# A change to a kernel

A Trainium2 kernel in raw Bass. Each change is traced through the code before it is run; then its result is given, and at the end why.

## The inputs

From the reference program:

~~~python
D_MODEL = 1024
BATCH = 1
SEQ = 512
DEPTH = 2
DEC_BATCH = 8
DEC_SEQ = 1
PAST_LEN = 1024
PAGE_SIZE = 128
N_MIXERS = 2
N_CONV_LAYERS = (DEPTH + 1) // 2
N_ATTN_LAYERS = DEPTH // 2
SC_WIDTH = 3
GROUPS = ((128, 1), (512, 4), (2048, 16))
N_GROUPS = len(GROUPS)
H_SLOT = 8
HEAD_DIM = 64
ATTN_WIDTH = H_SLOT * HEAD_DIM
QKV_WIDTH = N_GROUPS * 3 * ATTN_WIDTH
N_BUCKETS = 32
MAX_DISTANCE = 2048
QB = 128
D_FF = 2816
FFN_CONV_WIDTH = 3
EPS = 1e-6
SCALE = HEAD_DIM ** -0.5
NEG = -1e30
kernel_name = 'hybrid_shortconv_dilated_swa_convffn_step'
_drawn_inputs = setup_inputs
def setup_inputs(seed: int = 0) -> dict:
    key = jax.random.key(seed)
    ks = jax.random.split(key, 24)
    def nrm(k, shape, scale):
        return scale * jax.random.normal(k, shape, jnp.float32)
    buf = [min(win, PAST_LEN) for win, _ in GROUPS]
    return {
        'x_prompt': nrm(ks[0], (BATCH, SEQ, D_MODEL), 1.0),
        'x_sample': nrm(ks[1], (DEC_BATCH, DEC_SEQ, D_MODEL), 1.0),
        'state_sc_conv': nrm(ks[2], (N_CONV_LAYERS, DEC_BATCH, SC_WIDTH - 1, D_MODEL), 1.0),
        'cache_kv_d1': nrm(ks[3], (N_ATTN_LAYERS, DEC_BATCH, buf[0], 2, H_SLOT, HEAD_DIM), 1.0),
        'cache_kv_d4': nrm(ks[4], (N_ATTN_LAYERS, DEC_BATCH, buf[1], 2, H_SLOT, HEAD_DIM), 1.0),
        'cache_kv_d16': nrm(ks[5], (N_ATTN_LAYERS, DEC_BATCH, buf[2], 2, H_SLOT, HEAD_DIM), 1.0),
        'state_ffn_conv': nrm(ks[6], (DEPTH, DEC_BATCH, FFN_CONV_WIDTH - 1, D_FF), 1.0),
        'norm_mix': 1.0 + nrm(ks[7], (DEPTH, D_MODEL), 0.02),
        'norm_ffn': 1.0 + nrm(ks[8], (DEPTH, D_MODEL), 0.02),
        'sc_w_in': nrm(ks[9], (N_CONV_LAYERS, D_MODEL, 3 * D_MODEL), D_MODEL ** -0.5),
        'sc_conv_w': nrm(ks[10], (N_CONV_LAYERS, SC_WIDTH, D_MODEL), SC_WIDTH ** -0.5),
        'sc_w_out': nrm(ks[11], (N_CONV_LAYERS, D_MODEL, D_MODEL), D_MODEL ** -0.5),
        'attn_w_qkv': nrm(ks[12], (N_ATTN_LAYERS, D_MODEL, QKV_WIDTH), D_MODEL ** -0.5),
        'attn_q_norm': 1.0 + nrm(ks[13], (N_ATTN_LAYERS, HEAD_DIM), 0.02),
        'attn_k_norm': 1.0 + nrm(ks[14], (N_ATTN_LAYERS, HEAD_DIM), 0.02),
        'attn_w_out': nrm(ks[15], (N_ATTN_LAYERS, ATTN_WIDTH, D_MODEL), ATTN_WIDTH ** -0.5),
        'rel_bias': nrm(ks[16], (N_BUCKETS, N_GROUPS * H_SLOT), 0.5),
        'ffn_w_gate': nrm(ks[17], (DEPTH, D_MODEL, D_FF), D_MODEL ** -0.5),
        'ffn_w_up': nrm(ks[18], (DEPTH, D_MODEL, D_FF), D_MODEL ** -0.5),
        'ffn_conv_w': nrm(ks[19], (DEPTH, FFN_CONV_WIDTH, D_FF), FFN_CONV_WIDTH ** -0.5),
        'ffn_conv_b': nrm(ks[20], (DEPTH, D_FF), 0.02),
        'ffn_w_down': nrm(ks[21], (DEPTH, D_FF, D_MODEL), D_FF ** -0.5),
    }
def setup_inputs(seed=0):
    import zlib
    import numpy as np
    out = dict(_drawn_inputs(seed))
    spreads = {}
    factors = {'attn_q_norm': 8.0, 'attn_k_norm': 4.128, 'ffn_conv_b': 5.049}
    for name, (base, spread) in spreads.items():
        noise = np.random.default_rng([zlib.crc32(name.encode()), seed]).standard_normal(out[name].shape)
        drawn = base * np.exp(spread * noise) if base else spread * noise
        out[name] = __import__('jax').numpy.asarray(drawn.astype(out[name].dtype))
    for name, factor in factors.items():
        out[name] = (out[name] * factor).astype(out[name].dtype)
    return out
~~~

## The kernel

This version passes the check below. Parts that the changes do not touch are left out, as marked.

~~~python
import math
from contextlib import ExitStack
import numpy as np
import concourse.bass as bass
from concourse import mybir
F32 = mybir.dt.float32
F32R = mybir.dt.float32r
ALU = mybir.AluOpType
ACT = mybir.ActivationFunctionType
AX_X = mybir.AxisListType.X
P = 128
D = 1024
# ... lines 13 to 15 left out
HALF = 260
# ... lines 17 to 21 left out
DH = 64
AW = H * DH
# ... lines 24 to 37 left out
SCALE = DH ** -0.5
# ... lines 39 to 91 left out
        self.eng, self.sem, self.base = eng, sem, 0
        self.it, self.per, self.local = 0, 0, 0
    def begin(self, it=0, per=0):
        self.it, self.per, self.local = it, per, 0
# ... lines 96 to 102 left out
def build(nc, x_prompt, x_sample, state_sc, cache1, cache4, cache16, state_ffn, norm_mix, norm_ffn, sc_w_in,
# ... lines 104 to 112 left out
    with ExitStack() as ctx:
        def sb(name, shape, dt=F32):
            return ctx.enter_context(nc.sbuf_tensor(name, shape, dt))
        def sem(name):
            return ctx.enter_context(nc.semaphore(name))
# ... lines 118 to 130 left out
        sq = sv[:, 0:2 * HALF].rearrange("p (h n) -> p h n", h=2)
# ... lines 132 to 137 left out
        newh_tok = sb("newh_tok", [P, 4 * P])
        ident = sb("ident", [P, P])
        rms_ones = sb("rms_ones", [P, P])
        head_ones = sb("head_ones", [P, P])
        gq = sb("gq", [P, 2])
        small = sb("small", [P, 8])
        ACTB = 2 * FK * 2 * HALF
        with ExitStack() as same:
            yh_r = same.enter_context(nc.sbuf_tensor("yh", [P, FK, 2, HALF], F32R))[:]
            yl_r = same.enter_context(nc.sbuf_tensor("yl", [P, FK, 2, HALF], F32R))[:]
        big = sb("big", [P, ACTB])
        yh = yh_r.bitcast(F32)
        NYT = NP_
        pos = [NYT * 2 * HALF]
        def attn(cols):
            o = pos[0]
            if o < FK * 2 * HALF < o + cols:
                o = (FK + NYT) * 2 * HALF
            pos[0] = o + cols
            assert pos[0] <= ACTB, pos[0]
            return big[:, o:o + cols]
        TT = SEQ + NS
        qka = attn(2 * 6 * SEQ).rearrange("p (u t n) -> p u t n", u=2, t=6)
        qk_t = attn(2 * TT).rearrange("p (t n) -> p t n", t=2)
        inv = attn(2 * TT).rearrange("p (t n) -> p t n", t=2)
        v_t = attn(2 * SEQ).rearrange("p (t n) -> p t n", t=2)
        pos[0] = (FK + NYT) * 2 * HALF
        kv_tok = attn(2 * NG * 4 * 2 * P).rearrange("p (u g t k d) -> p u g t k d", u=2, g=NG, t=4, k=2)
        tb = attn(2 * TBW).rearrange("p (j n) -> p j n", j=2)
        lg = attn(6 * P)
        pr = attn(6 * P)
        o32 = t1
        skv = sb("skv", [P, 3, NS, P])
        samp = sb("samp", [P, 3 * NG, NS])
        row_q = sb("row_q", [NG * NS, P])
        row_kv = sb("row_kv", [2 * NG * NS, P])
        rb = sb("rb", [NB + 1, NG * H])
        acc = ctx.enter_context(nc.psum_tensor("acc", [P, 2, 2, 512], F32))
        M = ctx.enter_context(nc.psum_tensor("M", [P, 2, 512], F32))
        N = ctx.enter_context(nc.psum_tensor("N", [P, 2, 512], F32))
        chunk_loaded = [sem(f"chunk_loaded{s}") for s in range(4)]
        hi_done = sem("hi_done")
        split_done = sem("split_done")
        chunk_used = sem("chunk_used")
        acc_free = sem("acc_free")
        dve_chain = sem("dve_chain")
        act_chain = sem("act_chain")
        x_in = [sem(f"x_in{i}") for i in range(2)]
        xs_arrived = sem("xs_arrived")
        gain_rows_in = sem("gain_rows_in")
        rows_in = sem("rows_in")
        gains_in = sem("gains_in")
        rb_in = sem("rb_in")
        pool_set = sem("pool_set")
        setup_t = sem("setup_t")
        params_ready = sem("params_ready")
        gain_ready = sem("gain_ready")
        xt_ready = sem("xt_ready")
        x_ready = sem("x_ready")
        h_ready = sem("h_ready")
        sq_ready = sem("sq_ready")
        hl_ready = sem("hl_ready")
        ssq_ready = sem("ssq_ready")
        ms_ready = sem("ms_ready")
        r_ready = sem("r_ready")
        u_ready = sem("u_ready")
        c0_ready = sem("c0_ready")
        rows_kept = sem("rows_kept")
        conv_done = sem("conv_done")
        silu_ready = sem("silu_ready")
        y_ready = sem("y_ready")
        yh_ready = sem("yh_ready")
        yl_ready = sem("yl_ready")
        rows_t = sem("rows_t")
        rows_tok = sem("rows_tok")
        vec_mm = sem("vec_mm")
        vec_sb = sem("vec_sb")
        vec_out = sem("vec_out")
        tab_out = sem("tab_out")
        tb_in = sem("tb_in")
# ... lines 218 to 223 stand in the diff
        softmax_steps = sem("softmax_steps")
        neg_ready = sem("neg_ready")
        e_ready = sem("e_ready")
        p_ready = sem("p_ready")
        pt_ready = sem("pt_ready")
        pt_act = sem("pt_act")
        pt_dve = sem("pt_dve")
        o_ready = sem("o_ready")
        o_kept = sem("o_kept")
        kt_ready = sem("kt_ready")
        vt_ready = sem("vt_ready")
        kt_kept = sem("kt_kept")
        vt_kept = sem("vt_kept")
        kv_out = sem("kv_out")
        rowq_t = sem("rowq_t")
        rowq_kept = sem("rowq_kept")
        rowq_out = sem("rowq_out")
        row_t = sem("row_t")
        row_kept = sem("row_kept")
        row_out = sem("row_out")
        hots_in = sem("hots_in")
        samp_rb = sem("samp_rb")
        skv_in = [sem(f"skv_in{i}") for i in range(3)]
        last_q_in = [sem(f"last_q_in{i}") for i in range(2)]
        last_k_in = sem("last_k_in")
        last_v_in = sem("last_v_in")
        samp_prod = sem("samp_prod")
        samp_lt = sem("samp_lt")
        samp_l = sem("samp_l")
        samp_m = sem("samp_m")
        samp_e = sem("samp_e")
        samp_p = sem("samp_p")
        samp_pt = sem("samp_pt")
        samp_pts = sem("samp_pts")
        samp_v = sem("samp_v")
        ys_hi = sem("ys_hi")
        ys_lo = sem("ys_lo")
        wo3_in = sem("wo3_in")
        wo3_hi = sem("wo3_hi")
        wo3_lo = sem("wo3_lo")
        wo_used = sem("wo_used")
        fin_t = sem("fin_t")
        fin_s = sem("fin_s")
        fin_xs = sem("fin_xs")
        out_done = sem("out_done")
        copied = sem("copied")
        stages, at = [], (0, 0, [0] * 4)
        for per_body, iters, tiles in ((12, 2, 12), (4, 2, 4), (4, FK // 2, 4), (12, 2, 4),
                                       (9 * NP_, 1, 9 * NP_), (8, 1, 8), (4, FK // 2, 4), (12, 2, 4)):
            stages.append(Stage(*at, per_body, iters, tiles))
            at = stages[-1].end()
        S_IN, S_OUT, S_GU0, S_DN0, S_QKV, S_WO, S_GU1, S_DN1 = stages
        DN_CUT = ((0, 8), (8, 15), (15, 22))
        def split_tiles(st, it, c):
            if (st is S_WO and it == 0) or (st is S_QKV and it == 1):
                return NP_ - 1
            return DK
        def kmajor(w):
            return w.rearrange("(k p) n -> p k n", p=P)
        SLOT = NS * P
        def free_slot(i):
            o = 6 * P + i * SLOT
            return held[:, o:o + SLOT].rearrange("p (b d) -> p b d", b=NS)
        def skey(ps, g):
            return free_slot(0) if ps == NP_ - 1 and g == 2 else skv[:, (0, 2, 0)[g]]
        def squery(ps, g):
            return free_slot(g) if ps == NP_ - 1 and g else skv[:, 1]
        def sval(ps, g):
            return skv[:, (1, 2, 0)[g]] if ps < NP_ - 1 else free_slot(NG + g)
        PT = (lg[:, 0:4 * P], lg[:, 4 * P:6 * P])
        PT_LAST = (held[:, 0:4 * P], held[:, 4 * P:6 * P])
        W = 2 * NS
        sl, lt = u[0:W, 2:2 + NSC], u[:, 2 + NSC:2 + NSC + NG * W].rearrange("p (g m) -> p g m", g=NG)
        se, pts = cv[0:W, 0:NSC], cv[:, NSC:NSC + NG * W].rearrange("p (g m) -> p g m", g=NG)
        hots = y32[0:NB].rearrange("p h n -> p (h n)")[:, 0:NSC + 2]
        rbs = newh[0:NB, 0:NG * NP_ * W].rearrange("p (g q b h) -> p g q b h", g=NG, q=NP_, b=NS)
        def logit_parts(bank):
            return (bank[0:W, 0, HALF:HALF + P], bank[0:W, 1, HALF:HALF + P], bank[0:W, 1, HALF + P:HALF + P + SK[2]])
        wo_h = yh_r[:, NYT:NYT + 2].rearrange("p f h n -> p (f h n)")[:, 0:DK * P].rearrange("p (m n) -> p m n", m=DK)
        wo_l = yl_r[:, NYT:NYT + 2].rearrange("p f h n -> p (f h n)")[:, 0:DK * P].rearrange("p (m n) -> p m n", m=DK)
# ... lines 304 to 315 left out
        def _(sp):
# ... lines 317 to 343 left out
            for i in range(2):
                sp.dma_start(gq[i * DH:(i + 1) * DH, 0:1], q_norm.rearrange("o d -> d o")).then_inc(gains_in, 16)
                sp.dma_start(gq[i * DH:(i + 1) * DH, 1:2], k_norm.rearrange("o d -> d o")).then_inc(gains_in, 16)
# ... lines 347 to 383 left out
            def weights(cc):
# ... lines 385 to 387 left out
                elif cc < 9 * NP_ + DK:
# ... lines 389 to 402 left out
            def pair_rows_out(p):
                sp.wait_ge(vt_kept, 3 * p + 3)
                sp.wait_ge(kt_kept, 3 * p + 3)
                cols = slice(p * P, (p + 1) * P)
# ... lines 407 to 420 left out
            def sample_loads(ps, c):
# ... lines 422 to 429 left out
                elif c == 1:
# ... lines 431 to 433 left out
                elif c == 2:
# ... lines 435 to 440 left out
                elif c == 3:
# ... lines 442 to 445 left out
                elif c == 4:
# ... lines 447 to 497 left out
        def _(pool):
            pool.memset(ident[:], 0.0).then_inc(pool_set, 1)
            pool.memset(rms_ones[:], 1.0 / D).then_inc(pool_set, 1)
            pool.memset(head_ones[:], 0.0).then_inc(pool_set, 1)
# ... lines 502 to 504 left out
            for i in range(2):
                pool.wait_ge(pool_set, 4 + i)
                s = slice(i * DH, i * DH + DH)
                pool.memset(head_ones[s, s], 1.0 / DH).then_inc(pool_set, 1)
# ... lines 509 to 512 left out
            with pool.Fori(0, NS) as b:
                n = 0
                for g, rows, pieces, desc in plan:
                    for i in range(pieces):
                        pool.wait_ge(chunk_used, b * 24 + (8 + 5 * n))
                        n += 1
                        lo = i * rows * row
                        pool.dma_start(
                            flat_out[g][bass.ds(b, 1), lo:lo + rows * row].rearrange("o (a c) -> (o a) c", a=desc),
                            flat_in[g][bass.ds(b, 1), lo + row:lo + row + rows * row]
# ... lines 523 to 544 left out
        UNITS = [(hh_, c) for hh_ in range(2) for c in range(NCLS)]
# ... lines 546 to 548 left out
        def _(act):
# ... lines 550 to 568 left out
            def gained(norm, m, n):
# ... lines 570 to 577 left out
                nc.scalar.activation(sq, x[:, bass.ds(m, 1)].rearrange("p o h n -> p (o h) n"),
# ... lines 579 to 653 left out
            def rows_out(layer):
# ... lines 655 to 658 left out
                for j in range(4):
                    lo, hi = j * nt, (j + 1) * nt
                    if lo < ns:
                        n = min(hi, ns) - lo
                        act.dma_start(srows[lo:lo + n, :], newh_tok[0:n, j * P:(j + 1) * P]).then_inc(out_done, 16)
                    if hi > ns:
                        a = max(lo, ns)
                        act.dma_start(prows[a - ns:hi - ns, :], newh_tok[a - lo:nt, j * P:(j + 1) * P]) \
# ... lines 667 to 687 left out
            def pt_copy(n, pt=PT):
                act.wait_ge(pt_ready, n + 1)
                nc.scalar.activation(pt[0], N[:, 0, :], ACT.Copy).then_inc(pt_act, 1)
            def head_rms(q):
# ... lines 692 to 695 left out
                ch.after(nc.scalar.activation(t, N[:, :, 0:HALF], ACT.Ln, bias=small[:, 7:8]))
                nc.scalar.activation(t, t, ACT.Exp, scale=-0.5).then_inc(inv_ready, 1)
            def keep_v(p, g):
# ... lines 699 to 701 left out
                nc.scalar.activation(kv_tok[:, p % 2, g, :, 1, :], N[:, 0, :].rearrange("p (t d) -> p t d", t=4),
# ... lines 703 to 722 left out
            def sample_y(ps, bank):
                act.wait_ge(samp_v, ps + 1)
                for h2 in range(2):
                    s = slice(h2 * DH, h2 * DH + DH)
                    last = nc.scalar.activation(yh_r[s, ps, :, HP:HALF],
                                                bank[s, 1, HALF + h2:HALF + W:2].rearrange("p (h n) -> p h n", h=2),
                                                ACT.Copy)
                last.then_inc(ys_hi, 1)
            for cc in range(9 * NP_):
# ... lines 732 to 749 left out
                elif c:
                    head_rms(p * 6 + 2 * (c // 3) + c % 3 - 1)
                step(S_QKV, 0, cc)
                if c % 3 < 2:
                    q = p * 6 + 2 * (c // 3) + c % 3
                    act.wait_ge(qk_ready, q + 1)
                    nc.scalar.activation(sq, qk_t[:, q % 2, :].rearrange("p (h n) -> p h n", h=2),
# ... lines 757 to 788 left out
        def _(dve):
# ... lines 790 to 801 left out
            def gained(norm, m, n, last=False):
# ... lines 803 to 810 left out
                V.tensor_tensor(ssq[:], ssq[:], sq, ALU.add).then_inc(ssq_ready, 1)
            def rms(norm):
                dve.wait_ge(ms_ready, 2 * norm + 1)
                V.tensor_scalar(r[:], N[:, :, 0:HALF], EPS, None, ALU.add).then_inc(ms_ready, 1)
# ... lines 815 to 841 left out
            V.tensor_copy(params[:, 0:7 * DK], N[:, 1, 0:7 * DK]).then_inc(params_ready, 1)
            V.tensor_copy(x[:, :, :, HP:HALF],
                          N[:, 1, 64:64 + DK * NS].rearrange("p (m h n) -> p m h n", m=DK, h=2))
# ... lines 845 to 854 left out
            for v in range(DK):
                it, j = v // 4, v % 4
                for c, dst in enumerate((bb[:], cc_[:], xx)):
# ... lines 858 to 863 left out
                    if v == 0 and c == 1:
                        dve.wait_ge(setup_t, 2)
                        V.tensor_copy(params[:, 7 * DK:NPC], N[:, 0, 0:8 * FK])
                        V.tensor_copy(hist_sc[:].rearrange("p x f -> p (x f)"), N[:, 0, 8 * FK:8 * FK + P])
                        V.tensor_copy(hist_ffn[:, 0].rearrange("p x f -> p (x f)"), N[:, 1, 0:16 * FK]) \
# ... lines 869 to 880 left out
                if v == 0:
                    dve.wait_ge(setup_t, 3)
                    V.tensor_copy(hist_ffn[:, 1].rearrange("p x f -> p (x f)"), N[:, 1, 0:16 * FK]) \
# ... lines 884 to 887 left out
            def rows_flush(n):
                dve.wait_ge(rows_t, n + 1)
                if n == 0:
                    V.tensor_copy(newh_tok[:, 0:P], N[:, 1, 0:P])
                    V.tensor_copy(newh_tok[0:16, P:2 * P], N[0:16, 1, P:2 * P]).then_inc(rows_tok, 1)
                else:
                    dve.wait_ge(out_done, 16 * (2 if n == 1 else 7 + 2 * NG))
                    nt = 18 * FK // 4
                    V.tensor_copy(newh_tok[0:nt, :], N[0:nt, 1, :]).then_inc(rows_tok, 1)
            for m in range(DK):
# ... lines 898 to 901 left out
                if m == 1:
# ... lines 903 to 905 left out
                    V.tensor_copy(vec_sb_t[:, 1024:1536], N[0:H, 0, :]).then_inc(vec_sb, 1)
# ... lines 907 to 955 left out
            def unit_pt(n, pt=PT):
                dve.wait_ge(pt_ready, n + 1)
                V.tensor_copy(pt[1], N[:, 1, 0:256]).then_inc(pt_dve, 1)
            def unit_o(n, bank=M):
                h2, cls = UNITS[n % 8]
                dve.wait_ge(o_ready, n + 1)
                s = slice(h2 * DH, h2 * DH + DH)
                dst = o32[s].rearrange("p h n -> p (h n)")[:, 0:SEQ].rearrange("p (i c) -> p i c", c=NCLS)[:, :, cls]
                V.tensor_copy(dst, bank[s, 1, 2 * P:3 * P]).then_inc(o_kept, 1)
            def unit_softmax(n, between=None):
                h2, cls = UNITS[n % 8]
# ... lines 967 to 969 left out
                ch.after(V.tensor_tensor_reduce(out=lg[:, 0:512], in0=M[:, 0, :], in1=tb[:, h2, b0:b0 + SEQ],
# ... lines 971 to 973 left out
                V.tensor_tensor_reduce(out=lg[:, 512:768], in0=M[:, 1, 0:256], in1=tb[:, h2, T0W:TBW],
# ... lines 975 to 1028 left out
            def keep_k(p, g):
# ... lines 1030 to 1032 left out
                V.tensor_copy(kv_tok[:, p % 2, g, :, 0, :], N[:, 1, :].rearrange("p (t d) -> p t d", t=4))                     .then_inc(kt_kept, 1)
# ... lines 1034 to 1053 left out
            def sample_max(ps, bank):
                dve.wait_ge(samp_l, ps + 1)
                for g, part in enumerate(logit_parts(bank)):
# ... lines 1057 to 1068 left out
            def sample_y(ps, bank):
                dve.wait_ge(ys_hi, ps + 1)
                for h2 in range(2):
                    s = slice(h2 * DH, h2 * DH + DH)
                    last = V.tensor_tensor(yl_r[s, ps, :, HP:HALF],
                                           bank[s, 1, HALF + h2:HALF + W:2].rearrange("p (h n) -> p h n", h=2),
# ... lines 1075 to 1122 left out
            for n in range(8):
                def between(n=n):
                    if n:
                        unit_o(n0 + n - 1, N)
# ... lines 1127 to 1146 left out
            unit_o(n0 + 7, N)
            pair_y(p)
            sample_y(p, acc[:, 1])
            def last_residual(m):
# ... lines 1151 to 1153 left out
                V.tensor_tensor(x[:, m], (M, N)[m % 2][:, :, 0:HALF], x[:, m], ALU.add).then_inc(x_ready, 1)
# ... lines 1155 to 1166 left out
            for t in range(4):
                dve.wait_ge(fin_t, t + 1)
                V.tensor_copy(ytok[:, t, :].rearrange("p (h n) -> p h n", h=2), (M, N)[t % 2][:]) \
# ... lines 1170 to 1173 left out
        def _(pe):
            T = nc.tensor
            def transpose(out, in_):
                k = in_.shape[0]
                return T.transpose(out, in_, ident[0:k, 0:k])
            def products(st, it, c, par, nk, xh, xl, k0, first, last, inserts=None, free_d=2):
                g = st.chunk(it, c)
                pe.wait_ge(split_done, g + 5)
                for k in range(nk):
                    if inserts and k in inserts:
                        inserts[k]()
                    for n, (w, a) in enumerate(((wh, xh), (wh, xl), (wl, xh))):
                        for h2 in range(2):
                            ins = T.matmul(acc[:, par, h2, 0:HALF], w[c % 2][:, k, :], a[:, k0 + k, h2, :],
# ... lines 1188 to 1192 left out
            def mean_square(norm):
                pe.wait_ge(ssq_ready, (norm + 1) * DK + 1)
                for h2 in range(2):
                    ins = T.matmul(N[:, h2, 0:HALF], rms_ones[:], ssq[:, h2, :], start=True, stop=True)
# ... lines 1197 to 1203 left out
            def k_step(dst, c, k, xh, xl, first, last):
                for n, (w, a) in enumerate(((wh, xh), (wh, xl), (wl, xh))):
                    for h2 in range(2):
                        ins = T.matmul(dst[:, h2, 0:HALF], w[c % 2][:, k, :], a[:, k, h2, :],
# ... lines 1208 to 1211 left out
            transpose(N[:, 1, 0:7 * DK], rows[0:7 * DK, 0, :])
            pe.wait_ge(xs_arrived, 16)
            for m in range(DK):
                ins = transpose(N[:, 1, 64 + m * NS:64 + (m + 1) * NS], xs_in[:, m * P:(m + 1) * P])
# ... lines 1216 to 1246 left out
            for k in range(DK):
                if k == 4:
                    pe.wait_ge(ms_ready, 2)
                    pe.wait_ge(rows_in, 16 * 11)
                    for i in range(2):
                        transpose(N[:, 0, i * 4 * FK:(i + 1) * 4 * FK], rows[0:4 * FK, 1 + i, :])
                    transpose(N[:, 0, 8 * FK:8 * FK + P], rows[:, 3, :])
                    for j in range(3):
                        n = min(P, 16 * FK - j * P)
                        ins = transpose(N[:, 1, j * P:j * P + n], rows[0:n, 4 + j, :])
# ... lines 1257 to 1259 left out
            def state_rows():
                pe.wait_ge(params_ready, 2)
                for j in range(3):
                    n = min(P, 16 * FK - j * P)
                    ins = transpose(N[:, 1, j * P:j * P + n], rows[0:n, 7 + j, :])
# ... lines 1265 to 1275 left out
                for k in range(DK - 1):
                    k_step(acc[:, c], c, k, yh_r, yl_r, k == 0, False)
            pe.wait_ge(yl_ready, DK)
            for c in range(2):
                k_step(acc[:, c], c, DK - 1, yh_r, yl_r, False, True).then_inc(chunk_used, 1)
            pe.wait_ge(rows_kept, DK + 1)
            pe.wait_ge(params_ready, 3)
            transpose(N[:, 1, 0:P], newh[:, 0:P])
            transpose(N[0:16, 1, P:2 * P], newh[:, P:P + 16]).then_inc(rows_t, 1)
            pe.wait_ge(rb_in, 32)
            pe.wait_ge(gain_ready, 1)
            for g, lo, out in ((0, 0, M[0:H, 0, :]), (0, 512, M[0:H, 1, :]),
                               (1, V0, N[0:H, 0, 0:256]), (2, V0 + 256, N[0:H, 0, 256:512])):
                w = out.shape[-1]
                ins = T.matmul(out, rb[:, g * H:(g + 1) * H], hotb[:, lo:lo + w], start=True, stop=True)
            ins.then_inc(vec_mm, 1)
            for c in range(2, 4):
                free_acc(S_OUT, 0, c)
                products(S_OUT, 0, c, c % 2, DK, yh_r, yl_r, 0, True, True)
            for c in range(4):
                free_acc(S_OUT, 1, c)
                products(S_OUT, 1, c, c % 2, DK, yh_r, yl_r, 0, True, True)
            pe.wait_ge(rows_tok, 1)
            pe.wait_ge(vec_sb, 1)
            def ffn(layer, gu, dn, y0, norm):
                for c in range(4) if norm is not None else (2, 3):
                    free_acc(gu, 0, c)
                    products(gu, 0, c, c % 2, DK, hh, hl, 0, True, True, first_chunk(norm) if c == 0 else None)
                with pe.Fori(1, FK // 2) as it:
                    for c in range(4):
                        free_acc(gu, it, c)
                        products(gu, it, c, c % 2, DK, hh, hl, 0, True, True)
                pe.wait_ge(rows_kept, DK + (layer + 1) * FK + 1)
                nt = 18 * FK // 4
                for j in range(4):
                    ins = transpose(N[0:nt, 1, j * P:(j + 1) * P], newh[:, j * nt:(j + 1) * nt])
                ins.then_inc(rows_t, 1)
                with pe.Fori(0, 2) as it:
                    for c in range(12):
                        k0, k1 = DN_CUT[c % 3]
                        if c % 3 == 0:
                            free_acc(dn, it, c // 3)
                        waits = {}
                        if c < 3:
                            waits[0] = lambda n=min(k1, FK - 1): pe.wait_ge(yl_ready, y0 + n)
                        if c == 2:
                            waits[FK - 1 - k0] = lambda: pe.wait_ge(yl_ready, y0 + FK)
                        products(dn, it, c, (c // 3) % 2, k1 - k0, yh_r, yl_r, k0, c % 3 == 0, c % 3 == 2, waits)
                pe.wait_ge(rows_tok, layer + 2)
            ffn(0, S_GU0, S_DN0, DK, 1)
            def unit_logits(n):
                h2, cls = UNITS[n % 8]
                k = qka[:, (n // 8) % 2]
                s = slice(h2 * DH, h2 * DH + DH)
                cq = slice(cls * P, (cls + 1) * P)
                if n:
                    pe.wait_ge(neg_ready, n)
                T.matmul(M[:, 0, :], k[s, 0, cq], k[s, 1, :], start=True, stop=True)
                T.matmul(M[:, 1, 0:P], k[s, 2, cq], k[s, 3, cq], start=True, stop=True)
                T.matmul(M[:, 1, P:2 * P], k[s, 4, cq], k[s, 5, cq], start=True, stop=True).then_inc(s_ready, 1)
            def unit_transpose(n):
                pe.wait_ge(p_ready, n + 1)
                for j in range(6):
                    ins = transpose(N[:, j // 4, (j % 4) * P:(j % 4 + 1) * P], pr[:, j * P:(j + 1) * P])
                ins.then_inc(pt_ready, 1)
            def unit_values(n, bank=M, pt=PT):
                h2, cls = UNITS[n % 8]
                v = kv_tok[:, (n // 8) % 2, :, :, 1]
                if n:
                    pe.wait_ge(o_kept, n)
                pe.wait_ge(pt_act, n + 1)
                pe.wait_ge(pt_dve, n + 1)
                s = slice(h2 * DH, h2 * DH + DH)
                out = bank[s, 1, 2 * P:3 * P]
                T.matmul(out, v[:, 1, cls, s], pt[1][:, 0:P], start=True, stop=False)
                T.matmul(out, v[:, 2, cls, s], pt[1][:, P:2 * P], start=False, stop=False)
                for t in range(4):
                    lo, hi = 32 * t, min(32 * t + 64, P)
                    ins = T.matmul(out[:, lo:hi], v[:, 0, t, s], pt[0][:, t * P + lo:t * P + hi],
                                   start=False, stop=(t == 3))
# ... lines 1356 to 1363 stand in the diff
                    if p or c > 1:
                        pe.wait_ge(vt_kept, 3 * p + c // 3)
                        pe.wait_ge(kt_kept, 3 * p + c // 3)
                else:
                    pe.wait_ge(inv_ready, 6 * p + 2 * (c // 3) + (1 if c % 3 == 2 else 0))
            def kv_transpose(p, g):
                pe.wait_ge(acc_free, S_QKV.tile(0, 9 * p + 3 * g + 2) + 3)
                for t in range(4):
                    ins = transpose(N[:, 0, t * P:(t + 1) * P], v_t[:, (3 * p + g) % 2, t * P:(t + 1) * P])
                ins.then_inc(vt_ready, 1)
                pe.wait_ge(norm_ready, 6 * p + 2 * g + 2)
                for t in range(4):
                    ins = transpose(N[:, 1, t * P:(t + 1) * P], qka[:, p % 2, 2 * g + 1, t * P:(t + 1) * P])
                ins.then_inc(kt_ready, 1)
            def query_row_transpose(ps, bank):
                transpose(bank[0:NG * NS, 0, HALF:HALF + P],
                          samp[:, 0:NG].rearrange("p t b -> p (t b)")).then_inc(rowq_t, 1)
            def row_transpose(ps, bank):
                transpose(bank[0:2 * NG * NS, 0, HALF:HALF + P],
                          samp[:, NG:3 * NG].rearrange("p t b -> p (t b)")).then_inc(row_t, 1)
            def sample_logits(ps, bank):
                if ps == 0:
                    pe.wait_ge(samp_rb, 1)
                    pe.wait_ge(hots_in, 16 * 5)
                else:
                    pe.wait_ge(ys_lo, ps)
                pe.wait_ge(samp_lt, 3 * ps + 3)
                for g, part in enumerate(logit_parts(bank)):
                    n = NBACK[g] + (1 if g == 2 else 0)
                    T.matmul(part[:, 0:n], rbs[:, g, ps].rearrange("p b h -> p (b h)"),
                             hots[:, SCOL[g]:SCOL[g] + n], start=True, stop=False)
                    if g == 2:
                        for j in range(2):
                            T.matmul(part[:, n:n + 2], rbs[:, j, ps].rearrange("p b h -> p (b h)"),
                                     hots[:, NSC - 2 + 2 * j:NSC + 2 * j], start=False, stop=False)
                    ins = T.matmul(part, lt[0:SK[g], g, :], ident[0:SK[g], 0:SK[g]], start=False, stop=True)
                ins.then_inc(samp_l, 1)
            def sample_probs(ps, bank):
                pe.wait_ge(samp_p, ps + 1)
                for g in range(NG):
                    n = SK[g]
                    ins = transpose(bank[0:n, 0, HALF + g * W:HALF + (g + 1) * W], se[:, SCOL[g]:SCOL[g] + n])
                ins.then_inc(samp_pt, 1)
            def sample_values(ps, bank, b0, b1):
                if b0 == 0:
                    pe.wait_ge(samp_pts, ps + 1)
                    if ps < NP_ - 1:
                        pe.wait_ge(skv_in[1], 80 * ps + 80)
                        pe.wait_ge(skv_in[2], 32 * ps + 32)
                        pe.wait_ge(skv_in[0], 80 * ps + 80)
                    else:
                        pe.wait_ge(last_v_in, 16 * 4)
                for b in range(b0, b1):
                    for g in range(NG):
                        n = SK[g]
                        ins = T.matmul(bank[:, 1, HALF + 2 * b:HALF + 2 * b + 2], sval(ps, g)[0:n, b, :],
                                       pts[0:n, g, 2 * b:2 * b + 2], start=(g == 0), stop=(g == NG - 1))
                if b1 == NS:
                    ins.then_inc(samp_v, 1)
            for cc in range(9 * NP_):
                p, c = divmod(cc, 9)
                n0, spare = (p - 1) * 8, acc[:, 1 - cc % 2]
                def at(p=p, c=c, n0=n0, spare=spare):
                    if p and c == 0:
                        n_read(p, 0)
                        kv_transpose(p - 1, 2)
                        row_transpose(p - 1, spare)
                        pe.wait_ge(tb_in, 16 * p)
                        unit_logits(n0)
                    if p and c:
                        n_read(p, c)
                        unit_transpose(n0 + c - 1)
                        if c < 8:
                            unit_logits(n0 + c)
                        unit_values(n0 + c - 1)
                    if not p:
                        n_read(p, c)
                    if c % 3:
                        head_sums(p * 6 + 2 * (c // 3) + c % 3 - 1)
                    elif c:
# ... lines 1444 to 1481 left out
            for n in range(8):
                unit_logits(n0 + n)
                if n:
                    unit_values(n0 + n - 1, N, PT_LAST)
# ... lines 1486 to 1503 left out
            unit_values(n0 + 7, N, PT_LAST)
# ... lines 1505 to 1510 left out
            for m in range(DK):
                if m >= 2:
                    pe.wait_ge(x_ready, m + (3 * DK - 1))
                for i, (w, a) in enumerate(((wo_h, yh_r), (wo_h, yl_r), (wo_l, yh_r))):
                    for h2 in range(2):
                        ins = T.matmul((M, N)[m % 2][:, h2, 0:HALF], w[:, m, :], a[:, NP_ - 1, h2, :],
# ... lines 1517 to 1536 left out
            for t in range(4):
                if t >= 2:
                    pe.wait_ge(fin_s, t - 1)
                for k in range(DK):
                    ins = transpose((M, N)[t % 2][:, k // 4, (k % 4) * P:(k % 4 + 1) * P],
# ... lines 1542 to 1551 left out
_OUTS = [(1, SEQ, D), (NS, 1, D), (1, 1, 2, D)] + [(1, 1, min(w, SEQ), 2, H, DH) for w, _ in GROUPS] + \
    [(2, 1, 2, FF), (1, NS, 2, D)] + [(1, NS, k, 2, H, DH) for k in KEEP] + [(2, NS, 2, FF)]
def kernel(**inputs):
# ... lines 1555 to 1566 left out
    for i, shape in enumerate(_OUTS):
# ... lines 1568 to 1571 left out
~~~

## The check

Each version is built for the chip and then run in the instruction-level simulator with its race detector on. The run must end, and the outputs must be finite and agree with the reference within bounds. A version can fail by a data race, a semaphore race, a deadlock, NaN or inf, wrong values, a read of memory that it has not written, or a refusal by the build. The simulator fills memory that was never written with NaN and refuses most reads of bytes that still belong to an earlier tile. The race detector takes semaphore waits and drains, with what follows from them, as order. Queue order serves between TensorE's matmuls and transposes, except in the row-tile case below; on another engine it does not order a compute instruction's write after an earlier compute instruction's read, whatever the distance. It also counts as data races, when nothing orders them, two engines on one PSUM bank and 32-partition quadrant, reads included; two matmuls from different row tiles of one tiling mode into one bank and quadrant; and two Pool instructions in which different Q7 cores both read or both write the same 16 partitions, the cores being counted from each operand's start partition. A wait on an engine's compute instruction covers its earlier compute instructions. Most reads of SBUF or PSUM bytes last written under another tensor's name are refused, padding included.

## Change 1, to the kernel above

~~~diff
--- before.py
+++ after.py
@@ -218,6 +218,7 @@
         qk_ready = sem("qk_ready")
         qsq_ready = sem("qsq_ready")
         qms_ready = sem("qms_ready")
+        half_sums = sem("half_sums")
         inv_ready = sem("inv_ready")
         norm_ready = sem("norm_ready")
         s_ready = sem("s_ready")
@@ -1356,8 +1357,22 @@
                 ins.then_inc(o_ready, 1)
             def head_sums(q):
                 pe.wait_ge(qsq_ready, q + 1)
-                for h2 in range(2):
-                    ins = T.matmul(N[:, h2, 0:HALF], head_ones[:], sq[:, h2, :], start=True, stop=True)
+                lo, hi = slice(0, DH), slice(DH, P)
+                if q < 6 and q % 2 == 0:
+                    for i, (a, b) in enumerate(((lo, hi), (hi, lo))):
+                        if i:
+                            ins.then_inc(half_sums, 1)
+                            pe.wait_ge(half_sums, q // 2 + 1)
+                        for h2, s in enumerate((a, b)):
+                            ins = T.matmul(N[:, h2, 0:HALF], head_ones[s, :], sq[s, h2, :], start=(i == 0),
+                                           stop=(i == 1))
+                elif q < 6:
+                    for h2 in range(2):
+                        for s in (lo, hi):
+                            ins = T.matmul(N[s, h2, 0:HALF], head_ones[:, s], sq[:, h2, :], start=True, stop=True)
+                else:
+                    for h2 in range(2):
+                        ins = T.matmul(N[:, h2, 0:HALF], head_ones[:], sq[:, h2, :], start=True, stop=True)
                 ins.then_inc(qms_ready, 1)
             def n_read(p, c):
                 if c % 3 == 1:
~~~

### Trace

1. The diff has two hunks.
   - Hunk 1 adds the semaphore `half_sums`.
   - Hunk 2 rewrites `head_sums(q)` into three branches. For q = 0, 2, 4 there are four K=64 matmuls into `N` banks 0 and 1, split by a PE increment and a PE wait on `half_sums`. For q = 1, 3, 5 there are four matmuls with 64 output partitions each, into partition halves of `N`. For q >= 6 the old two matmuls remain. `qsq_ready` is still awaited at the top, and `qms_ready` is still incremented once on the last `ins`.

2. Semaphore supply. The printed declarations come to somewhat over one hundred names, lists expanded. The Trainium skill's overview gives 256 per NeuronCore, of which some are reserved, so one more likely fits. The name is new, and only `head_sums` touches it in the printed lines.

3. Which q values arrive, and how often? The call is `head_sums(p * 6 + 2 * (c // 3) + c % 3 - 1)` under `if c % 3:`. For p=0: c=1 gives q=0, c=2 gives 1, c=4 gives 2, c=5 gives 3, c=7 gives 4, c=8 gives 5. For p=1, c=1 gives q=6, the old branch; the last is p=3, c=8, q=23. Each q comes once, in order.

4. Semaphore values. q=0: one increment takes `half_sums` from 0 to 1, wait for 0//2+1 = 1. q=2: to 2, wait 2. q=4: to 3, wait 3. Each wait needs every increment so far, and all come from one engine in order, so no different increment can meet it. Can the wait hang? The incrementing matmul stands ahead of it on the same PE queue and depends on nothing later. No cycle forms.

5. The even branch, matmul by matmul, at q=0. `N` is `[P, 2, 512]` F32, so `N[:, h2]` is exactly one 2 KiB bank.
   - i=0, h2=0: rows 0-63 into bank 0, start=True.
   - i=0, h2=1: rows 64-127 into bank 1, start=True. This `ins` then takes the `half_sums` increment.
   - PE waits for 1.
   - i=1, h2=0: rows 64-127 into bank 0, start=False, stop=True.
   - i=1, h2=1: rows 0-63 into bank 1, start=False, stop=True.

6. Do two row tiles meet in one bank unordered? The PSUM page says different row tiles of one mode writing one bank and quadrant collide unless software synchronises them. Inside i=0 the two tiles go to different banks, and likewise inside i=1. Across the passes, bank 0 gets lo then hi, and bank 1 gets hi then lo. The increment sits on the second matmul of i=0, and a wait on an engine's compute instruction covers its earlier compute instructions, so both first-pass writes are complete before the second pass starts. That closes both banks. An increment on the first matmul alone would not have covered bank 1; the printed code rebinds `ins` through the inner loop, so it is the second.

7. Accumulation. Each start=True matmul writes all 128 output partitions and columns 0:260, so it clears the bank's bits in all four quadrants and sets those columns. The start=False matmul covers the same partitions and columns and therefore adds. The groups open together are in different banks, so neither start clears the other's bits.

8. Values of the split sum. Pool sets `head_ones` to 0.0 and then `head_ones[s, s]` to 1/64 for both halves. Rows 0-63 yield the head-0 mean in output partitions 0-63 and zeros elsewhere; rows 64-127 yield the mirror. Their sum is the full block-diagonal product. Bank 1 merely adds in the opposite order, and one addend is zero. Values agree.

9. The odd branch, q=1. `head_ones[:, lo]` is `[128, 64]`, and the output is `N[0:64, h2, 0:260]`; then `hi` goes to partitions 64-127. Output partition j of the `lo` piece sums rows 0-63 times 1/64, as before. Does the second start=True clear the first result? The zero region is the bank times the written quadrants: quadrants 0-1 for `lo`, 2-3 for `hi`. They are disjoint, and start clears bits only, not data. All use the full 128 rows, so there are no differing row tiles. The PSUM page also allows different column tiles in one bank on disjoint partitions.

10. Legality of operands. Stationary `head_ones[s, :]` and moving `sq[s, h2, :]` share start partition 0 or 64, and N=260 fits one bank. `unit_logits` has F32 operands `k[s, 0, cq]` at the same row halves, and `unit_values` writes `bank[s, 1, ...]` from `v[..., s]`. Those fit the start rule of 0/32/64/96 in the TensorE page. `sq` is fully written: 2 x 260 = 520 columns, and `qk_t[:, q % 2, :]` has TT = 512 + 8 = 520.

11. Neighbours: does an earlier write or read of `N` touch the new ones? At c=2, `n_read` waits `inv_ready` >= 1, so ACT has read q=0's sums before q=1 writes; that also orders q=1 after the row-tiled pass. At c=3 it waits `inv_ready` >= 2 before anything further. At c=4 it waits `vt_kept` and `kt_kept` >= 1, so the copies from `N` are done before q=2 restarts with row tiles; c=7 repeats this with 2. At c=1, p=0 there is no `n_read` wait, but earlier users of `N` are separated by the waits `rows_tok`, `vec_sb` and `qsq_ready`. The small-K writers, `rows` with 56 rows, `xs_in` with 8 and `rb` with 33, are long since read: the `vec_sb` wait follows the DVE copy of `N[0:H, 0, :]`.

12. Readers after the sums. `head_rms` reads both banks; its wait lies in left-out lines but depends on `qms_ready`, whose count per q is unchanged at one. The final `ins` is the last matmul in every branch, so that completion covers all four. `sq` reuse downstream hangs on the same signal.

13. Remaining doubts. The later M, acc and transpose work uses other banks or follows the waits above. The `lo` and `hi` names are local to `head_sums`. No fault has been found. The riskiest access is the second-pass matmul from the other row half into the same bank, closed by `pe.wait_ge(half_sums, q // 2 + 1)` after an increment on the last first-pass matmul. The forecast is a pass.

Verdict before the run: it passes the check (chance of passing: 93 in 100).

### Result

The version passed the check. It also gave the right result on a Trainium2 chip.

## Why change 1 passed

A near version failed with a data race:

~~~text
PsumBankConflict: PSUM bank conflict (core 0): PE WRITE(N) and the earlier PE WRITE(N) both use PSUM bank 6, partitions 0-31, and nothing orders them: the earlier instruction is PE instruction #4837 and engine PE is only synchronized with PE instructions through #4818. PSUM collision: two Tensor Engine matmuls from different row tiles (stationary operands at SBUF partitions 0 and 64, tiling mode 64x128) write the same PSUM bank quadrant (partitions 0-127 and 0-127) without ordering. The PE array runs different row tiles of one tiling mode concurrently; on trn2 this is NRT error 1004 (PSUM_COLLISION) at 4 or more fp32 columns per matmul and silently wrong sums at 1-2 columns.
[cut]
~~~

From that version to this one:

~~~diff
--- before.py
+++ after.py
@@ -219,4 +219,5 @@
         qsq_ready = sem("qsq_ready")
         qms_ready = sem("qms_ready")
+        half_sums = sem("half_sums")
         inv_ready = sem("inv_ready")
         norm_ready = sem("norm_ready")
@@ -1360,4 +1361,7 @@
                 if q < 6 and q % 2 == 0:
                     for i, (a, b) in enumerate(((lo, hi), (hi, lo))):
+                        if i:
+                            ins.then_inc(half_sums, 1)
+                            pe.wait_ge(half_sums, q // 2 + 1)
                         for h2, s in enumerate((a, b)):
                             ins = T.matmul(N[:, h2, 0:HALF], head_ones[s, :], sq[s, h2, :], start=(i == 0),
~~~

The easiest place to break is the second pass of the `q < 6 and q % 2 == 0` branch. The first pass writes bank 0 of `N` from rows 0-63 and bank 1 from rows 64-127; the second swaps the halves, so each bank gets a matmul from the other row tile. The PSUM skill page says two row tiles may not access one bank at the same time and that software must order them.

`ins.then_inc(half_sums, 1)` sits on the last first-pass matmul, and `pe.wait_ge(half_sums, q // 2 + 1)` stands before the second pass. By the check's rule the wait covers that matmul and the earlier one, so both banks are ordered. The counts are 1, 2, 3 for q = 0, 2, 4.

The near version lacks only the semaphore, this increment and this wait. Its message names two PE writes to `N`, stationary operands at partitions 0 and 64, tiling mode 64x128, with nothing ordering them. That matches `head_ones[s, :]` in the two passes; which q it met is not printed.

Values hold because the second pass uses `start=False` on the partitions and columns that the first set, so the two halves of the contraction add up; the off-diagonal blocks of `head_ones` are zero, so one addend is zero and the order of adding does not matter. In the odd branch each start touches its own quadrants, and all 128 rows are used.

The trace in hindsight. The forecast was right. Step 6 decided it: the increment is on the second first-pass matmul, so the wait covers both banks. Steps 7 to 9 close the values.

Step 11 is partly unsupported: it says "ACT has read q=0's sums" once `inv_ready` reaches 1, and that the small-K writers are "long since read"; the first rests on the partly left-out `head_rms`, and the second on waits spread over left-out lines. Step 12 likewise leans on the left-out wait of `head_rms`. Step 2's "somewhat over one hundred names" is false: the printed declarations come to 99 with the lists expanded, and 100 with `half_sums`. Its conclusion stands, and the build passed with the added semaphore.

The result settles, for the simulator, the neighbours of `N` and the operand legality; the chip run gave the right result too.

To carry over. When a matmul is split by contraction rows so that two row tiles of one tiling mode accumulate into one PSUM bank, check for a wait that covers the first tile's matmuls, such as one on a semaphore increment on the last matmul of its pass, or an explicit drain, before the other tile writes that bank.
